# A change to a kernel

A Trainium2 kernel in Tile. Each change is traced through the code before it is run; then its result is given, and at the end why.

## The inputs

From the reference program:

~~~python
D_MODEL = 1024
BATCH = 1
SEQ = 512
DEPTH = 2
CTX_LEN = 256
GRID_W = 64
EPS = 1e-6
ROPE_BASE = 10000.0
Q_BLOCK = 128
f32 = jnp.float32
H_A = 4
DH_A = 64
DV_A = 2 * DH_A
A_W = H_A * DV_A
H_B = 4
DH_B = 128
B_W = H_B * DH_B
GDN_CHUNK = 64
CONV_K = 5
H_C = 8
DH_C = 128
WIN_R = 8
WIN_C = 16
MIX_ODD = H_C * DH_C
MIX_EVEN = A_W + B_W
EVEN_IN = 3 * A_W + 4 * B_W + 4 * H_B
EVEN_CUTS = [A_W, 2 * A_W, 3 * A_W, 3 * A_W + 3 * B_W, 3 * A_W + 4 * B_W]
FF_HIDDEN = ((8 * D_MODEL // 3 + 255) // 256) * 256
N_EVEN = (DEPTH + 1) // 2
N_ODD = DEPTH // 2
N_MIXERS = 3
PLE_DIM = 256
D_FF = 4 * D_MODEL
RMS_EPS = 1e-6
SC_WIDTH = 3
ATTN_HEAD_DIM = 128
ATTN_HEADS_PER_GROUP = D_MODEL // ATTN_HEAD_DIM
DILATED_PATTERNS = ((128, 1), (512, 4), (2048, 16))
N_ATTN_GROUPS = len(DILATED_PATTERNS)
ROPE_THETA = 500000.0
ROPE_DIM = ATTN_HEAD_DIM // 4
D_RNN = 1280
N_LRU_BLOCKS = 10
LRU_BLOCK = D_RNN // N_LRU_BLOCKS
LRU_CONV_WIDTH = 4
LRU_C = 8.0
_drawn_inputs = setup_inputs
def setup_inputs(seed=0):
    out = dict(first_inputs(seed))
    for name, value in second_inputs(seed + 1).items():
        if name != "x":
            out[name + "_2"] = value
    return out
def setup_inputs(seed=0):
    import zlib
    import numpy as np
    out = dict(_drawn_inputs(seed))
    spreads = {}
    factors = {'norm_mix': 7.424,
     'norm_ffn': 4.554,
     'diff_qk_gain': 8.0,
     'diff_lambda': 8.0,
     'diff_subln': 52.936,
     'gdn_norm': 8.0,
     'na_qk_gain': 8.0,
     'na_rpb': 64.0,
     'norm_ple_2': 200.0,
     'norm_mix_2': 7.492,
     'norm_mlp_2': 33.485,
     'p_2': 8.0,
     'attn_w_qkv_2': 3.185,
     'attn_w_o_2': 3.198,
     'ple_w_gate_2': 8.0,
     'ple_w_proj_2': 8.0}
    for name, (base, spread) in spreads.items():
        noise = np.random.default_rng([zlib.crc32(name.encode()), seed]).standard_normal(out[name].shape)
        drawn = base * np.exp(spread * noise) if base else spread * noise
        out[name] = __import__('jax').numpy.asarray(drawn.astype(out[name].dtype))
    for name, factor in factors.items():
        out[name] = (out[name] * factor).astype(out[name].dtype)
    return out
~~~

## The kernel

This version passes the check below. Parts that the changes do not touch are left out, as marked.

~~~python
from contextlib import ExitStack
import concourse.bass as bass
import concourse.tile as tile
from concourse import mybir
from concourse.masks import make_identity
F32 = mybir.dt.float32
FR = mybir.dt.float32r
I32 = mybir.dt.int32
AF = mybir.ActivationFunctionType
ALU = mybir.AluOpType
AX = mybir.AxisListType.X
P = 128
D = 1024
KT = 8
L = 512
C = 256
T = L + C
NTT = T // P
FF = 2816
EPS = 1e-6
LAM_INIT = 0.8 - 0.6
WST = 2
# ... lines 23 to 29 stand in the diff
LATE = 3
PARTS = 34
NOP0 = 7
NOP1 = 6
LATER = (0, 1, 1, 1, 0, 0)
RSQRT_BITS = 1597463007.0
TWO_PI = 6.283185307179586
PI_A = 6.28125
PI_B = 0.0019340515136718750
PI_C = 1.2556659146e-06
PI_LO = 3.1415925
def blk(w, k0, kt, c0, n):
    return w[k0 * P : (k0 + kt) * P, c0 : c0 + n].rearrange("(k p) n -> p k n", p=P), kt, n
def cols(views):
    ((h, l),) = views
    return [(h[:, :, c : c + P], l[:, :, c : c + P]) for c in range(0, h.shape[2], P)]
class Weights:
    def __init__(self, b):
        self.b = b
        self.desc = []
        self.loaded = []
        self.done = []
        self.pos = 0
        self.hold = False
        self.taken = False
    def load(self, i):
        b = self.b
        n = sum(kt * m for _, kt, m in self.desc[i][0])
        stage = b.wpool.tile([P, 2048], F32, tag="wst", name="wst", bufs=WST)
        off = 0
        for ap, kt, m in self.desc[i][0]:
            b.nc.sync.dma_start(stage[:, off : off + kt * m].rearrange("p (k n) -> p k n", k=kt), ap)
            off += kt * m
        self.loaded.append((stage, n))
    def split(self, i):
        b = self.b
        nc = b.nc
        stage, n = self.loaded[i]
        self.loaded[i] = None
        desc, raw = self.desc[i]
        if raw:
            ((_, kt, m),) = desc
            self.done.append(stage[:, :n].rearrange("p (k n) -> p k n", k=kt))
            return
        hi = b.wpool.tile([P, 2048], FR, tag="whi", name="whi", bufs=WSP)
        lo = b.wpool.tile([P, 2048], FR, tag="wlo", name="wlo", bufs=WSP)
        nc.scalar.copy(hi[:, :n], stage[:, :n])
        nc.vector.tensor_tensor(lo[:, :n], stage[:, :n], hi.bitcast(F32)[:, :n], ALU.subtract)
        views = []
        off = 0
        for ap, kt, m in desc:
            views.append(
                tuple(t[:, off : off + kt * m].rearrange("p (k n) -> p k n", k=kt) for t in (hi, lo))
            )
            off += kt * m
        self.done.append(views)
    def ahead(self):
        if self.hold:
            return
        while len(self.loaded) < min(len(self.desc), self.pos + WST + 1):
            self.load(len(self.loaded))
        while len(self.done) < min(len(self.desc), self.pos + WSP):
            if self.taken and not self.desc[len(self.done)][1]:
                break
            self.split(len(self.done))
    def get(self):
        self.ahead()
        v = self.done[self.pos]
        self.done[self.pos] = None
        self.pos += 1
        return v
class Builder:
    def __init__(self, ctx, tc, I, out):
        self.tc = tc
        self.nc = nc = tc.nc
        self.I = I
        self.out = out
        self.steps = []
        self.scopes = {}
        self.packs = {}
# ... lines 110 to 112 left out
        self.wpool = ctx.enter_context(tc.tile_pool(name="wpool", bufs=2))
        self.keep = ctx.enter_context(tc.tile_pool(name="keep", bufs=1))
        self.tmp = ctx.enter_context(tc.tile_pool(name="tmp", bufs=2))
# ... lines 116 to 141 left out
    def enter(self, scope, **pools):
        st = self.scopes[scope] = ExitStack()
        for name, (bufs, space, *side) in pools.items():
# ... lines 145 to 147 left out
            setattr(self, name, st.enter_context(self.tc.tile_pool(name=name, bufs=bufs, **kw)))
# ... lines 149 to 178 left out
        return self.tmp.tile([P, 1024], F32, tag="t", name="t", bufs=4)[:, :n]
    def x(self, k, c0, n):
        return self.XT[:, k, c0 : c0 + n] if c0 < L else self.XC[:, k, c0 - L : c0 - L + n]
    def evac(self, dst, src, scale=None):
        self.turn ^= 1
        if self.turn:
            if scale is None:
                self.nc.scalar.copy(dst, src)
# ... lines 187 to 192 left out
    def split(self, src, hi, lo):
        self.nc.scalar.copy(hi, src)
        self.nc.vector.tensor_tensor(lo, src, hi.bitcast(F32), ALU.subtract)
# ... lines 196 to 211 left out
    def product(self, tiles, xh, xl, k0, kt, segs, outs, first=True, last=True):
        nc = self.nc
        for k in range(kt):
            st = first and k == 0
            sp = last and k == kt - 1
            for t, (wh, wl) in enumerate(tiles):
                for s, (c0, n) in enumerate(segs):
                    nc.tensor.matmul(outs[t][s], wh[:, k, :], xh[:, k0 + k, c0 : c0 + n], start=st, stop=False)
                for s, (c0, n) in enumerate(segs):
                    nc.tensor.matmul(outs[t][s], wh[:, k, :], xl[:, k0 + k, c0 : c0 + n], start=False, stop=False)
                for s, (c0, n) in enumerate(segs):
                    nc.tensor.matmul(outs[t][s], wl[:, k, :], xh[:, k0 + k, c0 : c0 + n], start=False, stop=sp)
    def pair(self, tiles, xh, xl, k0=0, kt=KT, outs=None, first=True, last=True):
# ... lines 225 to 229 left out
    def full(self, tiles, xh, xl, k0=0, kt=KT, first=True, last=True):
# ... lines 231 to 235 left out
    def token_major(self, views, lhs_h, lhs_l, ntiles, consume, rate=1):
        nc = self.nc
        outs = [None] * (ntiles // 2)
        for kk in range(2):
            ((wh, wl),) = views[kk]
            for i in range(ntiles // 2):
                if kk == 0:
                    outs[i] = self.ps()
                for j in range(2):
                    o = outs[i][:, j * L : (j + 1) * L]
                    for k in range(4):
                        st = kk == 0 and k == 0
                        sp = kk == 1 and k == 3
                        nc.tensor.matmul(o, lhs_h(4 * kk + k, 2 * i + j), wh[:, k, :], start=st, stop=False)
# ... lines 250 to 284 left out
        def tile(k):
            t = self.t(n)
            for c0, m in segs:
                v = t[:, c0 : c0 + m]
                g, c = gain(k, c0 > 0), bias(k, c0 > 0)
                if grid and c0 == 0:
                    f = lambda a: a.rearrange("p (r c) -> p c r", c=64)
                    nc.vector.tensor_tensor(
                        v.rearrange("p (c r) -> p c r", r=8), f(self.x(k, c0, m)), f(rb[:, 0:L]), ALU.mult
                    )
                else:
                    nc.vector.tensor_tensor(v, self.x(k, c0, m), rb[:, c0 : c0 + m], ALU.mult)
                nc.scalar.activation(self.hh[:, k, c0 : c0 + m], v, AF.Identity, bias=c, scale=g)
                if k % 2:
                    nc.scalar.activation(v, v, AF.Identity, bias=c, scale=g)
                else:
                    nc.vector.tensor_scalar(v, v, g, c, ALU.mult, ALU.add)
            eng = nc.vector if k % 2 else nc.gpsimd
            eng.tensor_tensor(self.hl[:, k, :], t, self.hh[:, k, :].bitcast(F32), ALU.subtract)
# ... lines 304 to 313 left out
    def feed(self, k):
        nc = self.nc
        self.squares(k, 0, L)
        if self.gain is not None:
            g = self.vec(self.gain[0], self.gain[1] * KT + k)
            hi = self.next[0][:, k, :]
            nc.scalar.activation(hi, self.XT[:, k, :], AF.Copy, scale=g)
            nc.vector.scalar_tensor_tensor(
                self.next[1][:, k, :], self.XT[:, k, :], g, hi.bitcast(F32), ALU.mult, ALU.subtract
# ... lines 323 to 329 left out
    def sums(self, views):
        nc = self.nc
        ps = self.ps()
        for j, a in enumerate(views):
# ... lines 334 to 338 left out
    def later(self, use):
# ... lines 340 to 345 left out
        if self.seen == 2:
# ... lines 347 to 352 left out
            nc.scalar.copy(self.rb, ps[:, 0:L])
# ... lines 354 to 374 left out
    def ada_first(self):
        nc, w = self.nc, self.I["ada_w"][0]
        pe, act, dve = nc.tensor.engine, nc.scalar.engine, nc.vector.engine
        bufs = {"wst": WST, "whi": WSP, "wlo": WSP}
        def chunk(pair, r, *tags):
            for kk, tag in enumerate(tags):
                ap, kt, m = blk(w, 4 * kk, 4, pair[r] * 512, 512)
                st = self.wpool.tile([P, kt * m], F32, tag=tag, name=tag, bufs=bufs[tag])
                v = st.rearrange("p (k n) -> p k n", k=kt)
# ... lines 384 to 399 left out
    def ada_rows(self, v, part, after=None):
        nc = self.nc
        l, chunks, r, kk = part
        st, sp = r == kk == 0, r == len(chunks) - 1 and kk == 1
        if st:
# ... lines 405 to 407 left out
        with ExitStack() as order:
            if after is not None:
                order.enter_context(self.tc.issue_after(after))
            for k in range(4):
                if k == 1:
                    order.enter_context(self.tc.high_priority())
                nc.tensor.matmul(
                    ps[32 * k : 32 * k + 32, :], self.c2[:, a + 32 * k : a + 32 * k + 32], v[:, k, :],
                    start=st, stop=sp,
# ... lines 417 to 420 left out
        nc.scalar.copy(row, ps)
# ... lines 422 to 426 left out
        for r, n in enumerate(chunks):
# ... lines 428 to 449 left out
    def mod_norm(self, l, grid=False, first=None):
        G = self.tmp.tile([P, KT, 2], F32, tag="G", name="G")
# ... lines 452 to 456 left out
    def norm_steps(self, l, grid=False, fill=()):
# ... lines 458 to 462 left out
        for i, st in enumerate(steps):
            if i < len(parts):
                self.ada_step(parts[i])
            self.step(st)
# ... lines 467 to 473 left out
    def feed_mod(self, k, n):
        nc = self.nc
        hi, lo, _, G = self.feeds
        for z, (c0, m) in enumerate([(0, L)] + ([(L, C)] if n > L else [])):
            self.squares(k, c0, m, nc.gpsimd)
            g = G[:, k, z : z + 1]
            h = hi[:, k, c0 : c0 + m]
            nc.scalar.activation(h, self.x(k, c0, m), AF.Copy, scale=g)
            nc.vector.scalar_tensor_tensor(
                lo[:, k, c0 : c0 + m], self.x(k, c0, m), g, h.bitcast(F32), ALU.mult, ALU.subtract
            )
    def swiglu(self, l):
# ... lines 486 to 498 left out
        def product(tile):
            o = self.ps()
            hi, lo, _, _ = self.feeds
            self.product([tile], hi, lo, 0, KT, segs, [[o[:, a:e] for a, e in at]])
            return o
        parts = [(0, 8), (8, 7), (15, 7)]
        for q, (t0, nt) in enumerate(parts):
# ... lines 506 to 509 left out
            for i in range(nt):
                def up(v, i=i, start=q == 0 and i == 0):
# ... lines 512 to 517 left out
                    if start:
                        nc.scalar.copy(rb, self.rbcast(n)[:, 0:n])
# ... lines 520 to 525 left out
                    for z, (run, _) in enumerate(runs):
# ... lines 527 to 560 left out
        I = self.I
# ... lines 562 to 687 left out
def even_mixer(b):
# ... lines 689 to 695 left out
    def start():
# ... lines 697 to 701 left out
        pr = b.dt.tile([P, 2, 64], F32, name="lpr")
        nc.vector.tensor_tensor(pr, lv[:, 0::2, :], lv[:, 1::2, :], ALU.mult)
        s = b.dt.tile([P, 2], F32, name="lamt")
        nc.vector.tensor_reduce(s, pr, AX, ALU.add)
# ... lines 706 to 737 left out
    def qk(z):
        def consume(i, ps):
            xn = b.dt.tile([P, 2 * T], F32, tag="e", name="xn", bufs=2)[:, :1024]
            nc.scalar.copy(xn, ps)
# ... lines 742 to 791 left out
    def scores(h, j):
# ... lines 793 to 796 left out
        for m in range(2):
            rows = slice(64 * m, 64 * m + 64)
# ... lines 799 to 813 left out
    def mixed(u, st):
        e, z, n = st
# ... lines 816 to 820 left out
        nc.scalar.copy(pT[:, :n], pt[:, :n])
        return pt[:, T : T + P]
    def values(u, h, j, st, po):
        _, z, n = st
# ... lines 825 to 849 left out
    def gates(get):
        v = get()
        g = b.t(T)[0:16]
        def part(c0, n):
            ps = pp()
            b.product(v, b.hh, b.hl, 0, KT, [(c0, n)], [[ps[0:16, 0:n]]])
            nc.scalar.copy(g[:, c0 : c0 + n], ps[0:16, 0:n])
        return [lambda: part(0, L), lambda: part(L, C), lambda: gates2(g), gates3]
    def gates2(g):
# ... lines 859 to 863 left out
        beta, z, e, q, r = (mk(n) for n in ("beta", "gz", "ge", "gq", "gr"))
# ... lines 865 to 884 left out
    def gates3():
# ... lines 886 to 893 left out
        nc.scalar.copy(b.G, pg[:, :48].rearrange("p (d t c) -> p d t c", d=2, c=4))
# ... lines 895 to 900 left out
    def conv(get, i0):
        tiles = cols(get())
        xp, y = {}, {}
        def part(i, c0, n):
# ... lines 905 to 911 left out
            nc.scalar.copy(xp[i][:, a : a + n], ps[:, 0:n])
# ... lines 913 to 935 left out
        for i in (i0, i0 + 1):
            yield lambda i=i: part(i, 0, L)
            if i == i0 + 1 and i0 >= 8:
                yield lambda: (part(i, L, C), turned(i0))
            else:
                yield lambda i=i: part(i, L, C)
        if i0 >= 8:
            yield lambda: turned(i0 + 1)
    def gate(get, c):
# ... lines 945 to 957 left out
        for t in range(0, NTT, 2):
            yield lambda t=t: part(t)
# ... lines 960 to 965 left out
    def parts(get):
        late = []
        for make, i in between:
            if make is gates:
                one, two, three, four = gates(get)
                late = [three] + [lambda: None] * 4 + [four]
                yield one
                yield two
                continue
            for x in make(get, i):
                yield x
                if late and make is conv and i != 10:
                    late.pop(0)()
    def attention(get):
# ... lines 980 to 991 left out
        st, po = {}, {}
        for i in range(rounds):
            if i < len(units):
                st[i] = scores(*units[i])
            products((i + 0.7) / (rounds + LATE))
            if 0 <= i - 2 < len(units):
                h, j = units[i - 2]
                values(i - 2, h, j, st.pop(i - 2), po.pop(i - 2))
# ... lines 1000 to 1003 left out
            if 0 <= i - 1 < len(units):
                po[i - 1] = mixed(i - 1, st[i - 1])
# ... lines 1006 to 1030 left out
    b.scope_step("gc", gc=(1, None))
    b.scope_step("gs1", pss=(4, SP), gr=(1, None))
    fill = b.ada_parts(0, range(4, 12)) + (b.ada_parts(1, ADA_GDN) if b.two else [])
    b.step(lambda get: delta(b, get, fill), *[b.ada_block(f) for f in fill], raw=True, lazy=True)
    b.leave_step("gs1")
    b.step(b.open_ps)
    b.scope_step("mo", hp=(1, None, "right"), yp=(2, None, "right"))
    wo = b.I["even_w_out"][0]
    def load():
        b.hh = b.hp.tile([P, 7, T], FR, tag="hh", name="hh")
        b.hl = b.hp.tile([P, 7, T], FR, tag="hl", name="hl")
        for _ in b.last_scan:
            pass
        for k in range(7):
            y = b.yp.tile([P, T], F32, name="y")
            nc.sync.dma_start(y, b.Y[k])
            if b.dbg is not None:
                nc.sync.dma_start(b.dbg[0, k], y)
            b.split(y, b.hh[:, k, :], b.hl[:, k, :])
    def add(ps, k):
        b.residual(ps[:, 0:L], k, 0, L, b.mod(0, 2, k, 0))
        b.residual(ps[:, L:T], k, L, C, b.mod(0, 2, k, 1))
    b.step(load)
    for k in ((0, 4), (1, 5), (2, 6)):
        def first(v, k=k):
            for j in range(2):
                add(b.full(v[j : j + 1], b.hh, b.hl, 0, 7)[0], k[j])
        b.step(first, tuple(blk(wo, 0, 7, i * P, P) for i in k))
    def last(wl, v):
        tiles = cols(wl)
        for k in (3, 7):
            (o,) = b.full(v[k // 4 : k // 4 + 1], b.hh, b.hl, 0, 7, last=False)
            b.product([tiles[k]], *b.yl, 0, 1, [(0, L), (L, C)], [[o[:, 0:L], o[:, L:T]]], first=False)
            add(o, k)
            for i in (k // 4, k // 4 + 4, 2) if k == 3 else (1, 5, 6):
                add(b.full([tiles[i]], *b.yl, 0, 1)[0], i)
                b.feed_mod(i, T)
            b.feed_mod(k, T)
    b.leave_step("gc")
    b.leave_step("gv")
    b.leave_step("gd")
    b.leave_step("rp")
    b.step(lambda: b.open_mod(0, "left"))
    b.step(last, (blk(wo, 7, 1, 0, D),), tuple(blk(wo, 0, 7, i * P, P) for i in (3, 7)))
    b.leave_step("mo")
    b.leave_step("gs")
    b.step(lambda: delattr(b, "pa"))
    b.step(lambda: b.open_ps("b"))
def delta(b, get, fill):
    nc = b.nc
    order = [[4, 5, 0, 1, 2, 3], [5, 4, 3, 2, 1, 0]]
    six = lambda a: a.rearrange("p (t n) -> p t n", n=P)
    bcn = lambda a: a.unsqueeze(2).to_broadcast((P, NTT, P))
    halves = ((0, 3), (3, 6))
    ps1 = lambda: b.pss.tile([P, 512], F32, tag="ps1", name="ps1")
    psc = lambda: b.psc.tile([P, 512], F32, tag="psc", name="psc")
    tri = [b.cst(f"tri{d}", "gconsts") for d in range(2)]
    bm, dm = (b.cst(n, "gconsts") for n in ("bm", "dm"))
    at = lambda c, c0: slice((c - c0) * P, (c - c0 + 1) * P)
    three = lambda ps: six(ps[:, : 3 * P])
    triple = lambda a: a.unsqueeze(1).to_broadcast((P, 3, P))
    heads = {}
    spent, mark = 0.0, None
    def mm(out, lhsT, rhs, start=True, stop=True):
        nonlocal spent, mark
        mark = nc.tensor.matmul(out, lhsT, rhs, start=start, stop=stop)
        spent += 0.22 if lhsT.shape[-1] == P else 0.12
    idr = b.gk.tile([P, P], FR, name="idr")
    nc.vector.tensor_copy(idr, b.ident)
    off = [b.gk.tile([P, P], FR, name=f"off{d}") for d in range(2)]
    for d in range(2):
        nc.vector.tensor_scalar(off[d], tri[d], -1.0, 1e30, ALU.add, ALU.mult)
    sel = b.wpool.tile([P, 2048], FR, tag="wlo", name="rowsel", bufs=WSP).rearrange("p (j n) -> p j n", j=16)
    nc.vector.tensor_tensor(
        sel, bm.unsqueeze(1).to_broadcast((P, 16, P)), dm.unsqueeze(2).to_broadcast((P, 16, P)), ALU.mult
    )
    u32 = b.wpool.tile([P, 2048], F32, tag="wlo", name="u32", bufs=WSP)[:, : 2 * T]
    nc.vector.memset(u32, 0.0)
    u32 = u32.rearrange("p (d c n) -> p d c n", d=2, n=P)
    def common(h):
        H = heads[h] = {}
        kT, qT = ([b.x(r, c * P, P) for c in range(NTT)] for r in (4 + h, h))
        H.update(kT=kT, qT=qT)
        st = b.gc.tile([P, 10, NTT], F32, tag="st", name="st", bufs=2)
        ssk, H["ssq"], ik, rk = (st[:, i, :] for i in range(4))
        ktm = b.gr.tile([P, NTT, P], F32, tag="ktm", name="ktm")
        for src, ss in ((kT, ssk), (qT, H["ssq"])):
            for c0, c1 in halves:
                pt = ps1()
                for c in range(c0, c1):
                    nc.tensor.transpose(pt[:, at(c, c0)], src[c], b.ident)
                sq = three(b.t(3 * P))
                nc.scalar.activation(sq, three(pt), AF.Square)
                nc.vector.tensor_reduce(ss[:, c0:c1], sq, AX, ALU.add)
                if src is kT:
                    nc.scalar.copy(ktm[:, c0:c1], three(pt))
            yield
        b.rsqrt(ik, ssk, 1.0, EPS, rk)
        nc.vector.tensor_tensor(ik, ik, ik, ALU.mult)
        v = H["v"] = b.vt[:, h]
        nc.vector.tensor_tensor(v, v, bcn(rk), ALU.mult)
        gl = H["gl"] = b.gc.tile([P, 2, NTT], F32, tag="gl", name="gl", bufs=2)
        kg = H["kg"] = b.gc.tile([P, 2, NTT, P], F32, tag="kg", name="kg", bufs=2)
        F = []
        for d in range(2):
            f = b.gr.tile([P, NTT, P], F32, tag="F", name="F", bufs=2)
            kap, kgs = st[:, 4 + 2 * d, :], st[:, 5 + 2 * d, :]
            for c0, c1 in halves:
                pg = ps1()
                mm(three(pg), idr, triple(off[d]), start=True, stop=False)
                for c in range(c0, c1):
                    mm(
                        pg[:, at(c, c0)], b.la[:, c, 4 * d + h : 4 * d + h + 1].to_broadcast((P, P)), tri[d],
                        start=False, stop=c == c1 - 1,
                    )
                for c in range(c0, c1):
                    nc.scalar.activation(
                        f[:, c], pg[:, at(c, c0)], AF.Relu, bias=b.G[:, d, c, h : h + 1], scale=-1.0
                    )
                last = three(pg)[:, :, (P - 1) * (1 - d)]
                nc.vector.tensor_tensor(kgs[:, c0:c1], last, b.G[:, d, c0:c1, h], ALU.subtract)
                nc.scalar.activation(gl[:, d, c0:c1], last, AF.Exp)
            nc.scalar.activation(f, f, AF.Exp, scale=-1.0)
            nc.scalar.activation(kgs, kgs, AF.Exp)
            nc.vector.tensor_tensor(kap, b.beta[:, :, 4 * d + h], ik, ALU.mult)
            nc.vector.tensor_tensor(kgs, kgs, kap, ALU.mult)
            nc.vector.tensor_scalar(kap, kap, -1.0, None, ALU.mult)
            nc.vector.tensor_tensor(f, f, bcn(kap), ALU.mult)
            for c in range(NTT):
                nc.scalar.activation(kg[:, d, c], ktm[:, c], AF.Copy, scale=kgs[:, c : c + 1])
            F.append(f)
            yield
        U = H["U"] = b.gr.tile([P, 2, NTT, P], F32, tag="U", name="U", bufs=2)
        A = H["A"] = b.gc.tile([P, 2, NTT, P], F32, tag="A", name="A", bufs=2)
        for src, dst in ((kT, U), (qT, A)):
            for c0, c1 in halves:
                pk = ps1()
                for c in range(c0, c1):
                    mm(pk[:, at(c, c0)], kT[c], src[c], start=True, stop=True)
# ... lines 1170 to 1181 stand in the diff
        um = b.cst("um", "gconsts").rearrange("p (d n) -> p d n", d=2)
        for d in range(2):
# ... lines 1184 to 1190 stand in the diff
        us = b.gr.tile([P, 2, 2 * NTT * 16], FR, tag="us", name="us")
        uf = uc.rearrange("p c e -> p (c e)")
        b.split(uf, us[:, 0], us[:, 1])
        u16 = b.wpool.tile([P, 2048], F32, tag="whi", name="u16", bufs=WSP)[:, : 2 * T]
        u16 = u16.rearrange("p (d c n) -> p d c n", d=2, n=P)
        for d in range(2):
# ... lines 1197 to 1202 stand in the diff
            pu = ps1()
            for i in range(2):
                o = pu[:, n2 * i : n2 * i + n2]
                mm(o, sel[:, j + i], us[:, 0], start=True, stop=False)
                mm(o, sel[:, j + i], us[:, 1], start=False, stop=True)
# ... lines 1208 to 1214 stand in the diff
            n, r = i + 1, 15 - i
            p4 = pr[:, : 2 * NTT * n].rearrange("p (d c j) -> p d c j", d=2, j=n)
            nc.vector.tensor_tensor(
                p4, dirs(pc, 0, NTT * 16 + r, [16, NTT], [1, n]),
                dirs(ub, i, r * n2 + NTT * 16 + r, [16, NTT], [n2, n]), ALU.mult,
            )
# ... lines 1221 to 1226 stand in the diff
                Pm[:, d].rearrange("p c (k e) -> p c k e", e=16), pc4[:, d].unsqueeze(2).to_broadcast((P, NTT, 8, 16)),
                bm.rearrange("p (k e) -> p k e", e=16).unsqueeze(1).to_broadcast((P, NTT, 8, 16)), ALU.mult,
            )
        yield
        Qm = b.gr.tile([P, 2, NTT, P], F32, tag="Qm", name="Qm")
        parts = [(d, c0, c1) for d in range(2) for c0, c1 in halves]
        for d, c0, c1 in parts:
            pt = ps1()
            for c in range(c0, c1):
                nc.tensor.transpose(pt[:, at(c, c0)], Pm[:, d, c], b.ident)
            nc.scalar.copy(Qm[:, d, c0:c1], three(pt))
        for d in range(2):
            for a in (0, 64):
# ... lines 1240 to 1248 stand in the diff
            for d, c0, c1 in parts:
                pv = ps1()
                mm(three(pv), idr, triple(idr), start=True, stop=False)
                for c in range(c0, c1):
                    mm(
                        pv[:, at(c, c0)], ul[:, d, c], Qm[:, d, c], start=False, stop=c == c1 - 1
                    )
                nc.scalar.copy(vv[:, d, c0:c1], three(pv))
                if (d, c0) == (0, 3):
                    yield
            yield
            for d, c0, c1 in parts:
                if l == 0:
                    pe = ps1()
                    for c in range(c0, c1):
                        mm(pe[:, at(c, c0)], Pm[:, d, c], vv[:, d, c], start=True, stop=True)
                elif c0 == 0:
                    J = ends[d][0]
                    pe = quarter(ps1())
                    for c in range(NTT):
                        mm(pe[J, c], Pm[J, d, c, J], vv[J, d, c, J], start=True, stop=True)
                pd = ps1()
                for c in range(c0, c1):
                    mm(pd[:, at(c, c0)], vv[:, d, c], Pm[:, d, c], start=True, stop=True)
                if l == 0:
                    nc.scalar.copy(Qm[:, d, c0:c1], three(pe))
                elif c0 == 0:
                    nc.scalar.copy(Qm[J, d, :, J], pe[J])
                nc.vector.tensor_copy(Pm[:, d, c0:c1], three(pd))
                if (d, c0) == (0, 3):
                    yield
            yield
        vv = b.gr.tile([P, 2, NTT, P], F32, tag="vv", name="vv")
        for d in range(2):
# ... lines 1283 to 1289 stand in the diff
            J, E = ends[d]
            pd = quarter(ps1())
            for c in range(NTT):
                mm(pd[J, c], vv[E, d, c, 0:H], Pm[E, d, c, E], start=True, stop=True)
            nc.scalar.copy(Pm[J, d, :, E], pd[J])
        yield
    def scan(h):
        H = heads[h]
        oa = six(b.acc)
        seen = set()
        S = [b.gc.tile([P, P], F32, tag=f"S{d}", name="S") for d in range(2)]
        for s in range(6):
            at_ = [order[d][s] for d in range(2)]
            pa, z, y, t = [None] * 2, [None] * 2, [None] * 2, [None] * 2
            for d, c in enumerate(at_):
                pa[d] = psc()
                if s:
                    mm(pa[d][:, 0:P], H["kT"][c], S[d], start=True, stop=True)
                    mm(pa[d][:, P : 2 * P], H["qT"][c], S[d], start=True, stop=True)
                    z[d] = b.gc.tile([P, P], F32, tag="zy", name="z", bufs=4)
                    nc.vector.scalar_tensor_tensor(
                        z[d], pa[d][:, 0:P], b.neG[:, d, c, h : h + 1], H["v"][:, c, :], ALU.mult, ALU.add
                    )
                    t[d] = b.gc.tile([P, P], F32, tag="qs", name="qs", bufs=2)
                    nc.scalar.activation(t[d], pa[d][:, P : 2 * P], AF.Copy, scale=b.eG[:, d, c, h : h + 1])
                else:
                    z[d] = H["v"][:, c, :]
            for d, c in enumerate(at_):
                pu = pa[d][:, 2 * P : 3 * P]
                mm(pu, H["P"][:, d, c], z[d], start=True, stop=True)
                y[d] = b.gc.tile([P, P], F32, tag="zy", name="y", bufs=4)
                nc.scalar.copy(y[d], pu)
            for d, c in enumerate(at_):
                if c in seen:
                    nc.vector.tensor_tensor(t[d], t[d], oa[:, c], ALU.add)
                pc = psc()
                if s < 5:
                    mm(pc[:, P : 2 * P], H["kg"][:, d, c], y[d], start=True, stop=True)
                mm(pc[:, 0:P], H["A"][:, d, c], y[d], start=True, stop=True)
                if s == 0:
                    nc.scalar.copy(S[d], pc[:, P : 2 * P])
                    nc.scalar.activation(oa[:, c], pc[:, 0:P], AF.Copy, scale=-1.0)
                else:
                    if s < 5:
                        nc.vector.scalar_tensor_tensor(
                            S[d], S[d], H["gl"][:, d, c : c + 1], pc[:, P : 2 * P], ALU.mult, ALU.add
                        )
                    nc.vector.tensor_tensor(oa[:, c], t[d], pc[:, 0:P], ALU.subtract)
            seen.update(at_)
            yield
        gt = six(b.t(T))
        nc.sync.dma_start(gt, b.gate[:, :, h * P : (h + 1) * P])
        o = b.acc
        sq = b.t(T)
        nc.scalar.activation(sq, o, AF.Square)
        r = b.tmp.tile([P, 8], F32, tag="rs", name="rs")[:, :NTT]
        nc.vector.tensor_reduce(r, six(sq), AX, ALU.add)
        w_ = b.tmp.tile([P, 8], F32, tag="rs2", name="rs2")[:, :NTT]
        nc.vector.tensor_scalar(w_, H["ssq"], EPS, 4.0 * P * EPS, ALU.add, ALU.mult)
        nc.vector.scalar_tensor_tensor(r, r, 4.0 / P, w_, ALU.mult, ALU.add)
        b.rsqrt(r, r, tag="nws")
        nc.vector.tensor_tensor(gt, gt, bcn(r), ALU.mult)
        yield
        nc.vector.tensor_tensor(six(o), six(o), gt, ALU.mult)
        y2 = b.t(T)
        for c0, c1 in halves:
            pt = psc()
            for c in range(c0, c1):
                nc.tensor.transpose(pt[:, at(c, c0)], o[:, c * P : (c + 1) * P], b.ident)
            b.evac(y2[:, c0 * P : c1 * P], pt[:, : 3 * P], b.vec("gdn_norm"))
        if h < 3:
            nc.sync.dma_start(b.Y[4 + h], y2)
        else:
            b.yl = [b.tmp.tile([P, 1024], FR, tag="t", name="yl", bufs=4)[:, :T].unsqueeze(1) for _ in range(2)]
            b.split(y2, b.yl[0][:, 0], b.yl[1][:, 0])
            if b.dbg is not None:
                nc.sync.dma_start(b.dbg[0, 7], y2)
        for r in (h, 4 + h):
            nc.sync.dma_start(b.XT[:, r, :], b.rest[:, r, 0:L])
            nc.sync.dma_start(b.XC[:, r, :], b.rest[:, r, L:T])
    work = []
    for h in range(4):
        work += [(GSLOT * h, common(h)), (GSLOT * h + 9, solve(h))]
        if h < 3:
            work.append((GSLOT * h + 9 + GSOLVE, scan(h)))
# ... lines 1375 to 1377 left out
    slot, given = 0, 0
# ... lines 1379 to 1391 left out
def odd_mixer(b):
# ... lines 1393 to 1425 left out
    def columns(view, groups, consume):
        ((wh, wl),) = view
        for t0, nt in groups:
            ps = b.ps()
            for js in ((0, 2), (1, 3)) if nt == 4 else ((0,), (1,)):
                for k in range(KT):
                    for j in js:
                        o = ps[:, 256 * j : 256 * j + 256]
                        at = slice((t0 + j) * P, (t0 + j + 1) * P)
# ... lines 1435 to 1439 left out
    def normed(ps, nt, dst, perm, gain):
        n = 256 * nt
        x = b.t(n)
        nc.scalar.copy(x, ps[:, :n])
# ... lines 1444 to 1503 left out
    def mixed(e):
# ... lines 1505 to 1508 left out
        nc.scalar.copy(pT, pt)
        return pT
    def values(p, h, t, pT):
        if t == 0:
            b.po = b.pa.tile([P, L], F32, tag="pa", name="po")
        hv = slice(h * P, (h + 1) * P)
# ... lines 1515 to 1525 left out
        if p < 3 or b.dbg is not None:
            y = b.na.tile([P, L], F32, tag="y", name="y", bufs=2)
            nc.scalar.copy(rows(y), src)
# ... lines 1529 to 1532 left out
        if p == 3:
            hi = rows(b.hh[:, k, :])
            nc.scalar.copy(hi, src)
            nc.vector.tensor_tensor(rows(b.hl[:, k, :]), src, hi.bitcast(F32), ALU.subtract)
# ... lines 1537 to 1568 left out
        tiles = cols(v)
# ... lines 1570 to 1615 left out
def dilated(b):
# ... lines 1617 to 1668 left out
    def scores(g):
        q, k = b.fm
        e = b.dil.tile([P, 4, NB[g] * P], F32, name=f"e{g}", tag=f"e{g}")
        s = b.dil.tile([P, 4, 4, 2], F32, name=f"st{g}", tag=f"st{g}")
# ... lines 1673 to 1710 left out
        b.E.append(e)
        b.st.append(s)
    def factors(hf):
        sd = b.dram.tile([L, 3, 8], F32, name="sd", tag=f"sd{hf}")
        for g in range(3):
            dv = sd[:, g, :].rearrange("(j p) z -> p j z" if g == 0 else "(p j) z -> p j z", p=P)
            nc.scalar.dma_start(dv, b.st[g].rearrange("p j h z -> p j (h z)"))
# ... lines 1718 to 1738 left out
    def values(hf):
# ... lines 1740 to 1746 left out
        E, V, fac = b.E, b.V, b.fac
# ... lines 1748 to 1750 left out
        def scaled(h, g):
            for j in range(4):
                _, kn, p0 = (rows0 if g == 0 else rows1)[j]
                ev = E[g][:, h, p0 : p0 + kn]
                nc.vector.tensor_scalar(ev, ev, fac[g][:, j, h : h + 1], None, ALU.mult)
        def turned(h, g):
            n = NB[g]
            pt = b.ps()
            for c in range(n):
                nc.tensor.transpose(pt[:, c * P : (c + 1) * P], E[g][:, h, c * P : (c + 1) * P], b.ident)
# ... lines 1761 to 1763 left out
        def summed(h, g):
            hv = slice(h * P, (h + 1) * P)
# ... lines 1766 to 1791 left out
    for hf in range(2):
        def clear():
            b.E, b.st, b.fm, b.V = [], [], [], []
# ... lines 1795 to 1858 left out
def constants():
# ... lines 1860 to 1878 left out
    for v, (t0, k0) in enumerate(((0, 0), (16, 8), (48, 32))):
# ... lines 1880 to 1893 left out
    same = q % 32 // 16 == x // 16
# ... lines 1895 to 1924 left out
def build(tc, I, out, parts=("1.0", "1.1", "2.0", "2.1"), dbg=None):
    with ExitStack() as ctx:
# ... lines 1927 to 1954 left out
        else:
# ... lines 1956 to 1960 left out
            def start():
                b.open_norm(("norm_mix_2", int(second[0][2])))
                b.scopes.setdefault("n2", ExitStack())
# ... lines 1964 to 1980 left out
    I = {
        k[3:-5]: nc.dram_tensor(k, v.shape, _mybir.dt.from_np(v.dtype), kind="ExternalInput").ap()
        for k, v in arrays.items()
    }
# ... lines 1985 to 1989 left out
~~~

## The check

Each version is built for the chip and then run in the instruction-level simulator with its race detector on. The run must end, and the outputs must be finite and agree with the reference within bounds. A version can fail by a data race, a semaphore race, a deadlock, NaN or inf, wrong values, a read of memory that it has not written, or a refusal by the build. The simulator fills memory that was never written with NaN and refuses most reads of bytes that still belong to an earlier tile. Tile gives a tile its slot at its first write; tiles of one tag take their slots in the order in which the code first writes them, while other ready work may be reordered; a deadlock over slots is found when the kernel is built. The race detector takes semaphore waits and drains, with what follows from them, as order. Queue order serves between TensorE's matmuls and transposes, except in the row-tile case below; on another engine it does not order a compute instruction's write after an earlier compute instruction's read, whatever the distance. It also counts as data races, when nothing orders them, two engines on one PSUM bank and 32-partition quadrant, reads included; two matmuls from different row tiles of one tiling mode into one bank and quadrant; and two Pool instructions in which different Q7 cores both read or both write the same 16 partitions, the cores being counted from each operand's start partition. A wait on an engine's compute instruction covers its earlier compute instructions. Most reads of SBUF or PSUM bytes last written under another tensor's name are refused, padding included.

## Change 1, to the kernel above

~~~diff
--- before.py
+++ after.py
@@ -23,7 +23,7 @@
 WSP = 2
 ADA_GDN = (0, 1, 2, 3, 6, 7, 8, 9, 10, 11)
 ADA_NA = (4, 5)
-GSLOT = 14
+GSLOT = 10
 GSOLVE = 20
 ADA_EVERY = 4.2
 ADA_LATE = 0.5
@@ -1170,12 +1170,11 @@
                 for d in range(2):
                     nc.vector.tensor_tensor(dst[:, d, c0:c1], three(pk), F[d][:, c0:c1], ALU.mult)
                 yield
-        H["P"] = b.gc.tile([P, 2, NTT, P], F32, tag="Pm", name="Pm", bufs=2)
         yield
     def dirs(t, o0, o1, *dims):
         return bass.AP(tensor=t.tensor, offset=t.offset + o0, ap=[t.ap[0], [o1 - o0, 2], *dims])
     def solve(h):
-        U, Pm = heads[h]["U"], heads[h]["P"]
+        U = heads[h]["U"]
         ud = b.t(2 * NTT * 32).rearrange("p (d c n) -> p d c n", d=2, n=32)
         for a in range(0, P, 32):
             nc.scalar.copy(ud[a : a + 32], U[a : a + 32, :, :, a : a + 32])
@@ -1184,7 +1183,7 @@
             nc.vector.tensor_tensor(
                 ud[:, d], ud[:, d], um[:, d].unsqueeze(1).to_broadcast((P, NTT, 32)), ALU.mult
             )
-        uc = b.gr.tile([P, 2 * NTT, 16], F32, tag="uc", name="uc")
+        uc = b.gr.tile([P, 2 * NTT * 16], F32, tag="pr", name="uc").rearrange("p (c e) -> p c e", e=16)
         nc.vector.tensor_reduce(uc, ud.rearrange("p d c (k e) -> p (d c) e k", e=16), AX, ALU.add)
         dmc = dm.unsqueeze(1).to_broadcast((P, 2 * NTT, 16))
         nc.vector.tensor_tensor(uc, uc, dmc, ALU.add)
@@ -1197,6 +1196,12 @@
             m = b.cst(f"lv{d}", "gconsts").unsqueeze(1).to_broadcast((P, NTT, P))
             nc.vector.tensor_tensor(u16[:, d], U[:, d], m, ALU.mult)
         yield
+        H = P // 2
+        lo, hi = slice(0, H), slice(H, P)
+        ends = ((lo, hi), (hi, lo))
+        uq = b.gr.tile([P, NTT, H], F32, tag="uq", name="uq")
+        for d, (J, E) in enumerate(ends):
+            nc.scalar.copy(uq[J], U[J, d, :, E])
         n2 = 2 * NTT * 16
         ub = b.gr.tile([P, 16 * n2], F32, tag="ub", name="ub")
         for j in range(0, 16, 2):
@@ -1208,7 +1213,7 @@
             nc.scalar.copy(ub[:, n2 * j : n2 * j + 2 * n2], pu[:, : 2 * n2])
             if j % 4 == 2:
                 yield
-        pc = b.gr.tile([P, n2], F32, tag="pc", name="pc")
+        pc = b.gr.tile([P, 2, n2], F32, tag="us", name="pc")[:, 0]
         nc.vector.tensor_copy(pc.rearrange("p (c e) -> p c e", e=16), dmc)
         pr = b.gr.tile([P, n2], F32, tag="pr", name="pr")
         for i in range(1, 16):
@@ -1221,6 +1226,7 @@
             nc.vector.tensor_reduce(dirs(pc, i, NTT * 16 + r, [16, NTT]), p4, AX, ALU.add)
             if i in (4, 8, 12):
                 yield
+        Pm = heads[h]["P"] = b.gc.tile([P, 2, NTT, P], F32, tag="Pm", name="Pm", bufs=2)
         pc4 = pc.rearrange("p (d c e) -> p d c e", d=2, e=16)
         for d in range(2):
             nc.vector.tensor_tensor(
@@ -1240,9 +1246,6 @@
                 j, e = (a, a + 32) if d == 0 else (a + 32, a)
                 nc.scalar.copy(u32[j : j + 32, d, :, e : e + 32], U[j : j + 32, d, :, e : e + 32])
         yield
-        H = P // 2
-        lo, hi = slice(0, H), slice(H, P)
-        ends = ((lo, hi), (hi, lo))
         quarter = lambda a: a[:, : NTT * H].rearrange("p (c n) -> p c n", n=H)
         for l, ul in enumerate((u16, u32)):
             vv = b.gr.tile([P, 2, NTT, P], F32, tag="vv", name="vv")
@@ -1283,7 +1286,7 @@
             J, E = ends[d]
             pv = quarter(ps1())
             for c in range(NTT):
-                mm(pv[E, c], U[J, d, c, E], Qm[J, d, c, J], start=True, stop=True)
+                mm(pv[E, c], uq[J, c], Qm[J, d, c, J], start=True, stop=True)
             nc.scalar.copy(vv[E, d, :, 0:H], pv[E])
         yield
         for d in range(2):
~~~

### Trace

1. Hunks in order.
 - `GSLOT` 14 → 10: start slots of `common(h)`, `solve(h)` and `scan(h)`.
 - `common`: the `tile()` call for tag "Pm" goes; `solve` no longer fetches it.
 - `uc`: tag "uc" → "pr", flat [P,192] viewed as (12,16).
 - `H`, `lo`, `hi`, `ends` move up. New `uq` [P,6,64] in `gr`, one slot, filled by two ScalarE copies.
 - `pc`: tag "pc" → "us", shape [P,2,192], half 0.
 - `Pm` is created after the pr loop and stored in `heads[h]["P"]`.
 - The last off-diagonal product reads `uq[J, c]` instead of `U[J, d, c, E]`.

2. Slot counts. `common` yields 2 (kT, qT) + 2 (F, d=0,1) + 4 (U and A by halves) + 1 = 9. `solve` yields 1 + 4 (j=2,6,10,14) + 3 (i=4,8,12) + 1 + 1 + 2·4 + 1 + 1 = 20. These match the constants 9 and `GSOLVE = 20`, so one slot is one yield. The driver loop's lines are left out. With 14: common(2) 28–36, solve(0) 9–28, scan(0) from 29. With 10: common(1) 10–18, solve(1) 19–38, common(2) 20–28, solve(0) still 9–28, scan(0) from 29. So common(2) and solve(1) are now traced beside the second half of solve(0).

3. "pr" and "us" tags. `uc(0)` is last read by `b.split(uf, ...)` in segment 1; `pr(0)` is first written in segment 6. `us(0)` is last read at j=14, before `pc(0)` is written. `pc(0)` is last read when Pm is built, segment 9, slot 17; `us(1)` comes at slot 19. What is read of each has been written under its own name: `tensor_copy(pc..., dmc)` covers 192 columns. `dirs` takes `t.ap[0]`, so the partition step of 384 follows. No fault here.

4. Pm. Does anything need `heads[h]["P"]` before it is stored? Only `scan` reads it, from slot 10h+29, while segment 9 of solve is slot 10h+17. P(2)'s first write, slot 37, follows P(0)'s last read, slot 34. That closes it.

5. `uq`. Row range J=lo gets d=0 and J=hi gets d=1; the product reads the same rows, shapes [64,64]. Operands remain F32 in SBUF on equal partitions. Space: uq adds 6·64·4 = 1536 bytes, `uc` and `pc` gave back 768 each, so the pool is level. One slot: uq(1) is written at slot 20 while uq(0) is read at slot 27. Does that lock? The uq(1) copy waits for the slot, but only solve(1)'s segment 19 needs its result, and it holds only U(1). U(2), first written at slot 24, takes the slot of U(0), whose last read is the u32 copy at slot 18. No cycle from uq alone.

6. Other `gr` tags of two overlapping solves: Qm(0) is last read at slot 27 and Qm(1) is written at 28; vv(0) is last read at 28 and vv(1) is written at 29; ub(0) is last read at 17 and ub(1) is written at 20. `u16` has two "whi" slots. `u32` is rewritten at 28 after its reads at 23 and 24. All in order.

7. `gc` tags with two slots, where common(2) must take head 0's slot. `st(2)`, slot 20: the late reader of st(0) is `tensor_scalar(w_, H["ssq"], ...)`, which needs nothing of the scan itself, so ready work may run it early. The four `sq` tiles of tag "t" then drain. The same dependence existed with 14 (slot 28 against 35).

8. `gl(2)`. It is first written in common(2) segment 3, slot 22: `nc.scalar.activation(gl[:, d, c0:c1], last, AF.Exp)`. With `bufs=2`, gl(0) and gl(1) fill both slots, so gl(2) needs gl(0) released. The last reader of gl(0) is scan(0), s=4: `S[d], S[d], H["gl"][:, d, c : c + 1], pc[:, P : 2 * P]`, slot 33.
 The input `last = three(pg)[...]` is a view of PSUM tile `pg = ps1()`. That pg cannot be released before this activation. Trips: d=0 makes pg for c0=0 and c0=3 (slot 22), d=1 two more (slot 23). The matmuls into them need only `idr`, `off`, `b.la` and `tri`, plus an F tile for the Relu, whose slots F(1,·) freed by slot 17. So four ps1 tiles wait for gl(0), and `pss=(4,SP)` has exactly four.

9. Can scan(0) reach s=4 meanwhile? Its own tiles come from `psc`, a separate pool. But s=0 runs `mm(pu, H["P"][:, d, c], z[d], ...)`, which needs the finished P(0). P(0) is finished by `nc.scalar.copy(Pm[J, d, :, E], pd[J])` with `pd = quarter(ps1())` at slot 28, after the ps1 tiles of segments 16–19 at slots 24–27. All are first written after the four pg tiles, as one tag keeps code order. Cycle: pg waits for gl(2)'s slot, that for scan(0), that for P(0), that for a ps1 slot, that for pg.

10. Does reordering open it? Work inside scan(0) cannot pass its data dependence on P(0), and ps1 tiles of one tag cannot pass each other. Nor does placement within a slot matter: slots 22–23 lie well before 24–28. Before the change, common(2) reached gl(2) at slots 30–31, after solve(0)'s last ps1 at 28, so scan(0) could run on `psc` alone and free gl(0).
 kg(2), likewise at slot 22, waits on scan(0) too, but its source is `ktm` in SBUF, so it holds no bank. A(2), slot 26, reads ps1 tile `pk` and waits for A(0) in the same manner; it would add to the cycle.

11. Weighing. Tag sharing, the moved Pm and uq are sound. The shortened slot distance gives a slot cycle over `gl` and the four ps1 banks on every schedule that keeps tag order. It is met when the kernel is built, before any value is computed. The remaining doubt is the unprinted driver loop, though both constants agree with the yield counts. Forecast: deadlock.

Verdict before the run: it deadlocks (chance of passing: 10 in 100).

### Result

The version deadlocked.

~~~text
DeadlockException: Deadlock detected!
Tile uq_3745 (needed by I-3746, InstTensorCopy from kernel.py::1204) is waiting for a slot of tag 'uq' (without tag= or offset=, a tile's tag is its name) of pool 'gr' (bufs=1); all of that tag's slots are held by uq_3426.
Tile rs2_5759 (needed by I-5760, InstTensorScalarPtr from kernel.py::1351) is waiting for a slot of tag 'rs2' (without tag= or offset=, a tile's tag is its name) of pool 'tmp' (bufs=2); all of that tag's slots are held by rs2_4714, rs2_5285.
Tile gl_3890 (needed by I-3902, InstActivation from kernel.py::1152) is waiting for a slot of tag 'gl' (without tag= or offset=, a tile's tag is its name) of pool 'gc' (bufs=2); all of that tag's slots are held by gl_3311, gl_3525.
Tile kg_3891 (needed by I-3919, InstActivation from kernel.py::1160) is waiting for a slot of tag 'kg' (without tag= or offset=, a tile's tag is its name) of pool 'gc' (bufs=2); all of that tag's slots are held by kg_3312, kg_3526.
Tile ps1_3995 (needed by I-3996, InstMatmult from kernel.py::1096) is waiting for a slot of tag 'ps1' (without tag= or offset=, a tile's tag is its name) of pool 'pss' (bufs=4); all of that tag's slots are held by ps1_3893, ps1_3903, ps1_3957, ps1_3967.
Tile wst_4044 (needed by I-4045, InstDMACopy from kernel.py::61) is waiting for a slot of tag 'wst' (without tag= or offset=, a tile's tag is its name) of pool 'wpool' (bufs=2); all of that tag's slots are held by wst_3938, wst_3989.
If the tiles on a line above must be live at the same time, raise bufs= for their tag or give some of them another tag.
  line 1989, in kernel: with _tile.TileContext(nc) as tc:
~~~

## Trying a fix

Steps 8 and 9 found it: `gl_3890` waits at line 1152 for `gl_3311` or `gl_3525`, so four `ps1` tiles stay held and `ps1_3995` cannot start. `GSLOT = 10` set it off. A third `gl` slot cuts the cycle; the unused rows 8 and 9 of `st` pay for it.

~~~diff
--- before.py
+++ after.py
@@ -1112,5 +1112,5 @@
         kT, qT = ([b.x(r, c * P, P) for c in range(NTT)] for r in (4 + h, h))
         H.update(kT=kT, qT=qT)
-        st = b.gc.tile([P, 10, NTT], F32, tag="st", name="st", bufs=2)
+        st = b.gc.tile([P, 8, NTT], F32, tag="st", name="st", bufs=2)
         ssk, H["ssq"], ik, rk = (st[:, i, :] for i in range(4))
         ktm = b.gr.tile([P, NTT, P], F32, tag="ktm", name="ktm")
@@ -1130,5 +1130,5 @@
         v = H["v"] = b.vt[:, h]
         nc.vector.tensor_tensor(v, v, bcn(rk), ALU.mult)
-        gl = H["gl"] = b.gc.tile([P, 2, NTT], F32, tag="gl", name="gl", bufs=2)
+        gl = H["gl"] = b.gc.tile([P, 2, NTT], F32, tag="gl", name="gl", bufs=3)
         kg = H["kg"] = b.gc.tile([P, 2, NTT, P], F32, tag="kg", name="kg", bufs=2)
         F = []
~~~

The head 2 `pg` tiles now drain before `scan(0)`. `A(2)` still waits for `scan(0)` and holds two `pk` banks, but two remain for `solve(0)` to finish `P(0)`. `gl(3)` waits only after slot 28, when `scan(0)` needs `psc` alone. Space: with slots padded to 32 bytes, `st` gives back 128 bytes, `gl` adds 64. The risk left is another wait inside the driver or the weight stream, whose lines are partly left out. Chance of passing: 79 in 100.

The patched version passed the check.

The run confirms that a third `gl` slot beside the smaller `st` suffices, with `kg`, `A` and `uq` as the change left them; the patched version was not run on a chip. It cures the fault and adds no order. It gives up no part of the change, only rows 8 and 9 of `st`, which no printed line uses. By the slot counts, starting `common(2)` later should also serve, at the price of overlap, but that was not run with the rest of the change. The smaller `st` was not tested alone.

## Why change 1 failed

The rule is in the text of the check: a tile gets its slot at its first write, tiles of one tag are first written in code order, and a deadlock over slots is found when the kernel is built. A PSUM bank stays held while any of its readers waits for a slot for its output. Before the change `GSLOT = 14` protected these lines: `gl(2)` came at slot 30, after the last `ps1` tile of `solve(0)` at slot 28.

On a chip. The build stops while the instructions are being ordered, so no program exists and nothing reaches a chip.

The trace in hindsight. Steps 8 and 9 decided it. The slot counts recount correctly: 9 and 20 yields, `gl(2)` at 22, `solve(0)` ending at 28. One aside is false. Step 10 says that `A(2)` "would add to the cycle"; `A(2)` holds only two `pk` tiles, two of the four banks, and the patched version passes with `A` at `bufs=2`. Step 5's "No cycle from uq alone" stands, although `uq` appears in the message: the patched version leaves `uq` as it was. Step 2 rested on the left-out driver loop; the results fit its one-yield-per-slot reading.

To carry over. When stages of a software pipeline are started closer together, recount each tag whose slots are freed only by a late stage. Where a blocked write reads a PSUM tile, count the banks held meanwhile against those the late stage's inputs still need.
